# A change to a kernel

A Trainium2 kernel in raw Bass. Each change is traced through the code before it is run; then its result is given, and at the end why.

## The inputs

From the reference program:

~~~python
D_MODEL = 1024
BATCH = 1
SEQ = 512
DEPTH = 2
CHUNK = 64
N_EVEN = (DEPTH + 1) // 2
N_ODD = DEPTH // 2
EPS = 1e-6
LN_EPS = 1e-5
ROPE_THETA = 10000.0
CONV_DIM = D_MODEL
CONV_WIDTH = 31
RWKV_HEAD = 64
RWKV_HEADS = D_MODEL // RWKV_HEAD
RWKV_DIM = RWKV_HEADS * RWKV_HEAD
LORA_DIM = 64
GN_EPS = 64e-5
ATT_HEADS = 16
ATT_HEAD_DIM = 128
ATT_DIM = ATT_HEADS * ATT_HEAD_DIM
IDX_HEADS = 8
IDX_HEAD_DIM = 64
TOPK_MAX = 256
Q_BLOCK = 128
EVEN_SIZES = (CONV_DIM, CONV_DIM, CONV_DIM,
              RWKV_DIM, RWKV_DIM, RWKV_DIM,
              LORA_DIM, LORA_DIM, RWKV_DIM)
EVEN_COLS = sum(EVEN_SIZES)
EVEN_OUT = CONV_DIM + RWKV_DIM
ODD_SIZES = (ATT_DIM, ATT_HEAD_DIM, ATT_HEAD_DIM,
             IDX_HEADS * IDX_HEAD_DIM, IDX_HEAD_DIM, IDX_HEADS,
             ATT_DIM)
ODD_COLS = sum(ODD_SIZES)
DEPTH_2 = 1
PLE_DIM = 256
D_MIX = D_MODEL
CONV_WIDTH_2 = D_MIX // 2
CONV_HEADS = 8
POOL_WIDTH = D_MIX - CONV_WIDTH_2
POOL_WINDOWS = (2, 4, 8, 16)
CONV_K = 3
def setup_inputs(seed=0):
    out = dict(first_inputs(seed))
    for name, value in second_inputs(seed + 1).items():
        if name != "x":
            out[name + "_2"] = value
    return out
def setup_inputs(seed=0):
    import zlib
    import numpy as np
    out = dict(_drawn_inputs(seed))
    spreads = {}
    factors = {'rwkv_w_up': 2.894, 'g_ple_2': 7.796}
    for name, (base, spread) in spreads.items():
        noise = np.random.default_rng([zlib.crc32(name.encode()), seed]).standard_normal(out[name].shape)
        drawn = base * np.exp(spread * noise) if base else spread * noise
        out[name] = __import__('jax').numpy.asarray(drawn.astype(out[name].dtype))
    for name, factor in factors.items():
        out[name] = (out[name] * factor).astype(out[name].dtype)
    return out
~~~

## The kernel

This version passes the check below. Parts that the changes do not touch are left out, as marked.

~~~python
# ... lines 1 to 3 stand in the diff
import concourse.bass as bass
from concourse import mybir
ALU = mybir.AluOpType
ACT = mybir.ActivationFunctionType
AX = mybir.AxisListType
F32 = mybir.dt.float32
F32R = mybir.dt.float32r
BF16 = mybir.dt.bfloat16
U32 = mybir.dt.uint32
I32 = mybir.dt.int32
D = 1024
S = 512
KT = 8
CH = 4
# ... lines 18 to 24 stand in the diff
NSP = 3
NUNITS = 48 + 57 + 16 + 40 + 16 + 16 + 1 + 8 + 16 + 256 + 8 + 2
TWO_PI = 2.0 * math.pi
MAGIC = 12582912.0
NEG = -1e30
VECS = [
# ... lines 31 to 34 left out
    ("pool_s", 4), ("conv_w2", 12), ("inv128", 1), ("inv64", 1), ("sgn128", 1), ("sgn64", 1),
]
VOFF = {}
_at = 0
for _n, _w in VECS:
    VOFF[_n] = (_at, _w)
    _at += _w
NVEC = _at
class Eng:
    def __init__(self, sem):
        self.sem, self.n, self.q, self.seen = sem, 0, [], {}
    def wait(self, *toks):
        for t in toks:
            if t is None or not t:
                continue
            if isinstance(t, list):
                self.wait(*t)
                continue
            k, (sem, v) = t[0].name, t
            if self.seen.get(k, 0) < v:
                self.seen[k] = v
                self.q.append((sem, v))
    def __call__(self, f, *a, w=(), inc=True, **k):
        self.wait(*w)
        self.q.append((f, a, k, (self.sem, 1) if inc else None))
        if inc:
            self.n += 1
        return (self.sem, self.n)
    def dma(self, f, dst, src, sem, w=()):
        self.wait(*w)
        self.q.append((f, (dst, src), {}, (sem[0], 16)))
        sem[1] += 16
        return (sem[0], sem[1])
    def last(self):
        return (self.sem, self.n)
    def play(self, eng):
        for x in self.q:
            if len(x) == 2:
                eng.wait_ge(x[0], x[1])
            else:
                f, a, k, inc = x
# ... lines 76 to 78 left out
                if inc is not None:
                    ins.then_inc(inc[0], inc[1])
class Slots:
    def __init__(self, aps):
        self.free = [(ap, []) for ap in aps]
    def take(self):
        assert self.free, "no free slot"
        return self.free.pop(0)
    def give(self, slot, *toks):
        self.free.append((slot[0], list(toks)))
def build(nc, t):
    order = []
    with ExitStack() as ctx:
        def sb(name, shape, dt=F32):
            return ctx.enter_context(nc.sbuf_tensor(name, shape, dt))
        def sem(name):
            return ctx.enter_context(nc.semaphore(name))
        V, A, G, T, Y = (Eng(sem(n)) for n in ("s_dve", "s_act", "s_pool", "s_pe", "s_sp"))
        dve, act, pool, pe, sp = nc.vector, nc.scalar, nc.gpsimd, nc.tensor, nc.sync
        banks = Slots([ctx.enter_context(nc.psum_tensor(f"ps{i}", [128, 512], F32))[:, :]
                       for i in range(8)])
        xT = sb("xT", [128, KT, S])
        hT = sb("hT", [128, 2, KT, S], F32R)
        wsp = sb("wsp", [128, NSP, 2, 1024], F32R)
        wsl = [Slots([wsp[:, i, :, :] for i in range(NSP)])]
        ringt = sb("ring", [128, RING, 1024])
        vec = sb("vec", [128, NVEC])
        mod = sb("mod", [128, 2, 24])
        cond = sb("cond", [128, 8])
        gsc = sb("gsc", [128, 2, 8])
        omka = sb("omka", [128, 8])
        ident = sb("ident", [128, 128])
        ones = sb("ones", [128, 128])
        bones = sb("bones", [128, 128])
        small = sb("small", [128, 8, 64])
        tmp = Slots([])
        def col(name, m=0):
            return vec[:, VOFF[name][0] + m:VOFF[name][0] + m + 1]
        class Phase:
            count = 0
            def __init__(self, ntmp):
                Phase.count += 1
                self.ctx, self.id, self.n, self.ntmp = ExitStack(), Phase.count, 0, ntmp
            def __call__(self, n, dt=F32):
                self.n += 1
                nm = f"p{self.id}_{self.n}"
                return self.ctx.enter_context(nc.sbuf_tensor(nm, [128, n], dt))[:, :]
            def temps(self):
                tmp.free = [(self(512), []) for _ in range(self.ntmp)]
            def leave(self, quiet=True):
                if quiet:
                    fence()
                self.ctx.close()
        def fence():
            toks = [e.last() for e in (V, A, G, T)]
            for e in (V, A, G, T, Y):
                e.wait(*toks)
        s_const = [sem("s_const"), 0]
        c_tok = Y.dma(sp.dma_start, vec[:, :], t["vec"][:, :], s_const)
        c_tok = Y.dma(sp.dma_start, ident[:, :], t["ident"][:, :], s_const)
        c_tok = Y.dma(sp.dma_start, ones[:, :], t["ones"][:, :], s_const)
        c_tok = Y.dma(sp.dma_start, bones[:, :], t["bones"][:, :], s_const)
        s_x = [sem("s_x"), 0]
        ring_sem = [[sem(f"s_w{i}"), 0] for i in range(RING)]
        st = {"loaded": 0, "used": 0, "split": 0, "hl": {}, "tok": {}, "ahead": 1, "pool": False}
# ... lines 144 to 146 left out
        def load_next(*w):
            n = st["loaded"]
            if n >= NUNITS:
                return
            slot = n % RING
            Y.wait(*w)
            s_, v_ = ring_sem[slot]
            Y.q.append((sp.dma_start, (ringt[:, slot, :], source), {"unit": n}, (s_, 16)))
            ring_sem[slot][1] += 16
            st["tok"][n] = (s_, v_ + 16)
            st["loaded"] += 1
        for _ in range(RING):
            load_next()
        x_tok = Y.dma(sp.dma_start, xT[:, :, :], t["xT"].rearrange("(k p) s -> p k s", p=128), s_x)
        def unit(name, u):
            n = st["used"]
            assert n == st["split"], "split ahead"
            order.append((name, u))
            st["used"] += 1
            st["split"] += 1
            return ringt[:, n % RING, :].rearrange("p (k m) -> p k m", m=128), st["tok"][n]
        def split_next():
            n = st["split"]
            if n >= NUNITS:
                return
            hl = wsl[0].take()
            raw = ringt[:, n % RING, :]
            a = A(act.activation, hl[0][:, 0, :], raw, ACT.Copy, w=[st["tok"][n], hl[1]])
            E, e = (G, pool) if st["pool"] else (V, dve)
            v = E(e.tensor_tensor, hl[0][:, 1, :], raw, hl[0][:, 0, :].bitcast(F32), ALU.subtract, w=[a])
            load_next(a, v)
            st["hl"][n] = (hl, v)
            st["split"] += 1
        def unit_hl(name, u, nxt=True):
            n = st["used"]
            if st["split"] == n:
                split_next()
            order.append((name, u))
            st["used"] += 1
            while nxt and st["split"] <= n + st["ahead"] and st["split"] not in UNSPLIT:
                split_next()
            hl, v = st["hl"].pop(n)
            return hl, hl[0].rearrange("p a (k m) -> p a k m", m=128), v
        def mm3(out, W, R, first=True, last=True, inc=True):
            T(pe.matmul, out, W[0], R[0], start=first, stop=False, inc=False)
            T(pe.matmul, out, W[0], R[1], start=False, stop=False, inc=False)
            return T(pe.matmul, out, W[1], R[0], start=False, stop=last, inc=inc)
        def split(src, hi, lo, w):
            a = A(act.activation, hi, src, ACT.Copy, w=w)
            return V(dve.tensor_tensor, lo, src, hi.bitcast(F32), ALU.subtract, w=[a])
        def proj_steps(name, u, rhs, out):
            hl, W, tok = unit_hl(name, u)
            b = banks.take()
            T.wait(tok, b[1])
            for k in range(8):
                r = mm3(b[0], (W[:, 0, k, :], W[:, 1, k, :]), (rhs[:, 0, k, :], rhs[:, 1, k, :]),
                        first=(k == 0), last=(k == 7), inc=(k == 7))
# ... lines 204 to 207 left out
        def proj(name, u, rhs, w=(), first=True, last=True, bank=None, nxt=True, wk=None):
            hl, W, tok = unit_hl(name, u, nxt)
            b = bank or banks.take()
            T.wait(tok, *w, *([b[1]] if first else []))
            for k in range(8):
                if wk:
                    T.wait(wk[k])
                r = mm3(b[0], (W[:, 0, k, :], W[:, 1, k, :]), (rhs[:, 0, k, :], rhs[:, 1, k, :]),
                        first=first and k == 0, last=last and k == 7, inc=(k == 7))
            wsl[0].give(hl, r)
            return b, r
# ... lines 219 to 221 left out
        def norm_stat(src, w):
            b = banks.take()
            for k in range(KT):
                q = tmp.take()
                a = A(act.activation, q[0], src[:, k, :], ACT.Square, w=[w[k], q[1]])
                r = T(pe.matmul, b[0], ones[:, :], q[0], start=(k == 0), stop=(k == 7), w=[a, b[1], c_tok])
                tmp.give(q, r)
            m = tmp.take()
            v = V(dve.tensor_scalar, m[0], b[0], 1.0 / D, 1e-6, ALU.mult, ALU.add, w=[r, m[1]])
            banks.give(b, v)
            return m, rsqrt(m[0], v)
        def norm_T(src, dst, g, shift=None, w=(), stat=None):
            m, v = stat or norm_stat(src, w)
            h_free = T.last()
            toks, late = [], []
            if dst is None:
                for k in range(KT):
                    toks.append(V(dve.scalar_tensor_tensor, out=src[:, k, :], in0=src[:, k, :],
                                  scalar=g[:, k:k + 1], in1=m[0], op0=ALU.mult, op1=ALU.mult, w=[v, w[k]]))
                tmp.give(m, toks[-1])
                return toks
            def low(k, x, a):
                if shift is None:
                    v2 = V(dve.tensor_tensor, dst[:, 1, k, :], x[0], dst[:, 0, k, :].bitcast(F32),
                           ALU.subtract, w=[a])
                else:
                    v2 = V(dve.scalar_tensor_tensor, out=dst[:, 1, k, :], in0=x[0], scalar=shift[:, k:k + 1],
                           in1=dst[:, 0, k, :].bitcast(F32), op0=ALU.add, op1=ALU.subtract, w=[a])
                tmp.give(x, v2)
                toks.append(v2)
            for k in range(KT):
                x = tmp.take()
                v2 = V(dve.scalar_tensor_tensor, out=x[0], in0=src[:, k, :], scalar=g[:, k:k + 1],
                       in1=m[0], op0=ALU.mult, op1=ALU.mult, w=[v, w[k] if w else None, x[1]])
                if shift is None:
                    a = A(act.activation, dst[:, 0, k, :], x[0], ACT.Copy, w=[v2, h_free])
                else:
                    a = A(act.activation, dst[:, 0, k, :], x[0], ACT.Identity, bias=shift[:, k:k + 1],
                          w=[v2, h_free])
                late.append((k, x, a))
                if k >= 2:
                    low(*late.pop(0))
            tmp.give(m, v2)
            for z in late:
                low(*z)
            return toks
        def split_all(src, w, free):
            a = [A(act.activation, hT[:, 0, k, :], src[:, k, :], ACT.Copy, w=[w[k], free]) for k in range(8)]
            return [V(dve.tensor_tensor, hT[:, 1, k, :], src[:, k, :], hT[:, 0, k, :].bitcast(F32), ALU.subtract,
                      w=[a[k]]) for k in range(8)]
        def residual(b, r, m, gate=None):
            if gate is None:
                v = V(dve.tensor_tensor, xT[:, m, :], b[0], xT[:, m, :], ALU.add, w=[r])
            else:
                v = V(dve.scalar_tensor_tensor, out=xT[:, m, :], in0=b[0], scalar=gate,
# ... lines 277 to 328 stand in the diff
        wl = ar(512)
        lup = ar(1024)
        msk = ar(512, mybir.dt.uint8)
        lvl = ar(128).rearrange("p (l n) -> p l n", l=1)
        lvh = ar(6 * 64).rearrange("p (l n) -> p l n", l=6)
        PP = ar(CH * 129).rearrange("p (c n) -> p c n", c=CH)
# ... lines 335 to 337 left out
        Bes, Khs = Slots([ar(512)]), Slots([ar(512)])
        bons = Slots([ar(512) for _ in range(3)])
        sets = Slots([{"KR": ar(1024).rearrange("p (c a n) -> p c a n", c=CH, a=2), "dd": ar(CH),
# ... lines 341 to 351 left out
        s_rc = [sem("s_rc"), 0]
# ... lines 353 to 358 left out
        V(dve.memset, abk[1], 0.0, w=[h_toks])
# ... lines 360 to 377 left out
        def conv(m, inp):
# ... lines 379 to 391 left out
            y_toks.append(tk)
        def shifted(name, u, mu_col, out, res, w=()):
            o = []
            yield from proj_steps(name, u, hT, o)
            b, r = o
            z = zs.take()
            a = A(act.activation, z[0][:, 1:], b[0], ACT.Copy, w=[r, z[1], z0])
            banks.give(b, a)
            d = tmp.take()
            g = G(pool.tensor_tensor, d[0], z[0][:, 0:S], z[0][:, 1:], ALU.subtract, w=[a, d[1]])
            v = V(dve.scalar_tensor_tensor, out=out, in0=d[0], scalar=mu_col, in1=z[0][:, 1:],
                  op0=ALU.mult, op1=ALU.add, w=[g, w])
            tmp.give(d, v)
            zs.give(z, v)
            res.append(v)
        res = []
        for _ in shifted("ein", 48, col("mu_l"), wl, res):
            pass
        v = res[0]
        wl_tok = A(act.activation, wl[0:64, :], wl[0:64, :], ACT.Tanh, w=[v])
        def prep(c, out):
            s = sets.take()
# ... lines 414 to 420 left out
            yield from shifted("ein", 24 + c, col("mu_r", c), r_[0], res, w=[r_[1]])
# ... lines 422 to 474 left out
            v2 = V(dve.reciprocal, PP[:, :, 0:1], p4[:, :, 63:64], w=[v])
# ... lines 476 to 483 left out
            KR = d["KR"]
            f4 = lambda ap: ap.rearrange("p (c n) -> p c n", c=CH)
            g1 = G(pool.tensor_tensor, KR[:, :, 0, :], f4(kk[0]), PP[:, :, 0:128], ALU.mult, w=[v, tkk, sw])
# ... lines 487 to 489 left out
            V.wait(g1)
# ... lines 491 to 506 left out
            for src, dst, tk_ in ((v_[0], "Vt", tv), (Be[0], "Bt", vB), (Kh[0], "Kt", vK)):
                b = banks.take()
                T.wait(tk_, b[1])
# ... lines 510 to 521 left out
        def invert(c, inp):
            d = inp["s"][0]
            KR = d["KR"]
# ... lines 525 to 529 left out
            T.wait(inp["tok"])
            ev = []
            for e in range(2):
                p = slice(64 * e, 64 * e + 64)
                for dst, lhs in ((AB, Be), (AK, Kh)):
                    for cc in range(0, CH, 2):
                        b = banks.take()
                        T.wait(b[1])
# ... lines 538 to 550 left out
            def turn(e, w):
                b = banks.take()
                T.wait(b[1], w)
# ... lines 554 to 570 left out
            for l in range(1, 7):
# ... lines 572 to 574 left out
                for e in range(2):
                    b = banks.take()
                    T.wait(b[1], toks[e], ev)
# ... lines 578 to 586 left out
                for e in range(2):
                    b = banks.take()
                    T.wait(b[1], p1[e])
# ... lines 590 to 603 left out
        def solve(c, inp):
            s = inp["s"]
            d = s[0]
            KR = d["KR"]
# ... lines 608 to 610 left out
            T.wait(ev)
            ts = V(dve.memset, Sbd, 0.0, w=[st2["y"]])
            by = banks.take()
            T.wait(by[1])
            for q in range(CH):
                b = banks.take()
                T.wait(b[1], ts, toks[0], toks[1])
# ... lines 618 to 626 left out
                T.wait(b[1], a)
# ... lines 628 to 634 left out
                T.wait(a)
                b = None
                if q < CH - 1:
                    b = banks.take()
                    T.wait(b[1])
# ... lines 640 to 643 left out
                for e in range(2):
                    ye = yo[64 * e:64 * e + 64, :]
                    T(pe.matmul, ye, Sbd[:, 64 * e:64 * e + 64], KR[:, q, 1, :], start=True, stop=False, inc=False)
                    T(pe.matmul, ye, SA[:, 64 * e:64 * e + 64], AB[:, e, q, 1, :], start=False, stop=False,
                      inc=False)
# ... lines 649 to 695 left out
        s_yb = [[sem(f"s_yb{i}"), 0] for i in range(8)]
# ... lines 697 to 708 left out
        o = [{} for _ in range(8)]
        ag_toks = []
        s_ag = [[sem(f"s_ag{i}"), 0] for i in range(8)]
        def conv_gate(tiles):
            for m in tiles:
                o = []
                yield from proj_steps("ein", 16 + m, hT, o)
                b, r = o
                x = tmp.take()
                a = A(act.activation, x[0], b[0], ACT.Silu, w=[r, x[1]])
                banks.give(b, a)
                tk = Y.dma(sp.dma_start, t["yd"][16 + m], x[0], s_ag[m], w=[a])
# ... lines 721 to 726 stand in the diff
            if i >= 2:
                gens.append((solve(i - 2, o[i - 2]), 24, 0.0, 1.0))
            if i <= 8:
                gens += [(invert(i - 1, o[i - 1]), 24, 0.0, 1.0), (conv(i - 1, ui), 31, 0.0, 0.97)]
            if i <= 7:
                gens += [(prep(i, o[i]), 26, 0.0, 0.9), (conv_in(i, ui), 8, 0.5, 1.0)]
            if i == 8:
# ... lines 734 to 742 stand in the diff
        yc = ar(4096).rearrange("p (k s) -> p k s", k=8)
        yb = ar(4096).rearrange("p (k s) -> p k s", k=8)
# ... lines 745 to 768 stand in the diff
            a2 = A(act.activation, q[0], yc[:, m, :], ACT.Square, w=[vs[m], q[1]])
            r = T(pe.matmul, b[0], ones[:, :], q[0], start=(m == 0), stop=(m == 7), w=[a2, b[1]])
            tmp.give(q, r)
        v = V(dve.tensor_scalar, mu[0], b[0], 1.0 / D, 1e-5, ALU.mult, ALU.add, w=[r, vs])
        banks.give(b, v)
# ... lines 774 to 783 stand in the diff
            ya_toks.append(G(pool.tensor_tensor, yc[:, m, :], yc[:, m, :], ag[:, m, :], ALU.mult, w=[a, ag_tok]))
        tmp.give(mu, v)
        h_toks = split_all(yc, ya_toks, r)
        x_toks = []
        for m in range(8):
            b, r = proj("eout", 2 * m, hT, wk=h_toks)
            v = V(dve.scalar_tensor_tensor, out=xT[:, m, :], in0=b[0], scalar=mod[:, 0, 16 + m:17 + m],
# ... lines 791 to 841 stand in the diff
            m, n = tmp.take(), tmp.take()
            v1 = V(dve.tensor_tensor, m[0], b[0], cosT, ALU.mult, w=[r, m[1], tt])
            V.wait(n[1])
            for p in range(0, 128, h):
                q = p + h if (p // h) % 2 == 0 else p - h
                v2 = V(dve.tensor_tensor, n[0][p:p + h, :], b[0][q:q + h, :], sinT[q:q + h, :], ALU.mult)
            banks.give(b, v2)
            g = G(pool.tensor_tensor, out, m[0], n[0], ALU.add, w=[v1, v2, w])
# ... lines 850 to 873 stand in the diff
        T.wait(tok, b[1])
        for q in range(4):
            for k in range(8):
                r = mm3(b[0][:, q * 8:q * 8 + 8],
                        [hT[:, i, k, q * 128:(q + 1) * 128] for i in range(2)], [W[:, i, k, 0:8] for i in range(2)],
                        first=(k == 0), last=(k == 7), inc=(k == 7))
        wsl[0].give(hl, r)
        wi = ar(32)
        wi_tok = A(act.activation, wi, b[0][:, 0:32], ACT.Copy, scale=8.0 ** -0.5, w=[r])
        banks.give(b, wi_tok)
        qi = ar(2048).rearrange("p (k s) -> p k s", k=4)
        qi_toks = []
# ... lines 886 to 902 stand in the diff
            v = None
            for h in range(8):
                e = h % 2
                b = banks.take()
                r = T(pe.matmul, b[0], qi[64 * e:64 * e + 64, h // 2, blk * 128:(blk + 1) * 128],
# ... lines 908 to 911 left out
                wc = wi[:, blk * 8 + h:blk * 8 + h + 1]
                if h == 0:
                    v = V(dve.tensor_scalar, acc[0], x[0], wc, None, ALU.mult, w=[a, wi_tok, acc[1]])
                else:
# ... lines 916 to 922 stand in the diff
            v = V(dve.tensor_tensor, acc[0], acc[0], x[0], ALU.add, w=[v, v2])
            cur = acc[0]
            for i in range(16):
                v = V(dve.max, m8, cur, w=[v, m8_free])
# ... lines 927 to 929 left out
            v = V(dve.tensor_tensor, x[0], x[0], val[0], ALU.mult, w=[v])
            v = V(dve.tensor_scalar, selb[:, blk, :], x[0], -1.0, -NEG, ALU.add, ALU.mult, w=[v])
            sel_toks.append(v)
# ... lines 933 to 948 stand in the diff
            evs = []
            Ps = []
            ready = []
            def normed(x):
                p, c4, a = x
                v = V(dve.reciprocal, c4[0][:, 3:4], c4[0][:, 2:3], w=[a])
                ready.append(A(act.activation, p[0], p[0], ACT.Copy, scale=c4[0][:, 3:4], w=[v]))
                sms.give(c4, ready[-1])
# ... lines 957 to 963 stand in the diff
                      w=[r, p[1], c4[1], sel_toks[blk]])
                banks.give(b, v)
                v = V(dve.tensor_scalar, c4[0][:, 1:2], c4[0][:, 0:1], -SC, None, ALU.mult, w=[v])
                a = A(act.activation, p[0], p[0], ACT.Exp, scale=SC, bias=c4[0][:, 1:2],
                      accum_out=c4[0][:, 2:3], w=[v])
                Ps.append((p, c4, a))
                if blk:
                    normed(Ps[blk - 1])
            normed(Ps[3])
            qTs.give(qT, r)
            yield
            for blk in range(4):
                p = Ps[blk][0]
                g = ready[blk]
                b = banks.take()
                T.wait(b[1], g)
                for s in range(4):
                    r = T(pe.transpose, b[0][:, s * 128:(s + 1) * 128], p[0][:, s * 128:(s + 1) * 128],
                          ident[:, :], inc=(s == 3))
                tmp.give(p, r)
                dst = PT[0][:, :, blk * 128:(blk + 1) * 128]
                srcb = b[0].rearrange("p (s q) -> p s q", s=4)
                if blk % 2:
                    e = V(dve.tensor_copy, dst, srcb, w=[r, PT[1]])
                else:
                    e = A(act.activation, dst, srcb, ACT.Copy, w=[r, PT[1]])
                banks.give(b, e)
# ... lines 991 to 1005 stand in the diff
            next(g)
            if old:
                next(old)
            nxt = {}
            if h < 15:
                q_part(h + 1, nxt)
            if old:
                next(old, None)
            old = g
        next(old)
        next(old, None)
        st["pool"] = False
        for half in range(2):
            h_toks = split_all(og[:, 8 * half:8 * half + 8, :], [og_toks[8 * half + k] for k in range(8)], T.last())
            x_toks = []
            for m in range(8):
# ... lines 1022 to 1027 stand in the diff
        f_toks = norm_T(xT, None, vec[:, o:o + 8], w=x_toks)
        o = VOFF["g_mix"][0]
        h_toks = norm_T(xT, hT, vec[:, o:o + 8], w=f_toks)
        ym = ar(4096).rearrange("p (k s) -> p k s", k=8)
        PADL = 16
        zp = [ar(S + 2 * PADL) for _ in range(3)]
        icnt = ar(2048).rearrange("p (g s) -> p g s", g=4)
        s_ic = [sem("s_ic"), 0]
        ic_tok = Y.dma(sp.dma_start, icnt, t["icnt"].rearrange("g s -> (g s)").partition_broadcast(128), s_ic)
# ... lines 1037 to 1094 left out
        W, tok = unit("pool", 0)
# ... lines 1096 to 1103 left out
        h_toks = split_all(ym, ymt, r)
        x_toks = []
# ... lines 1106 to 1109 left out
        h_toks = norm_T(xT, hT, vec[:, o:o + 8], w=x_toks)
# ... lines 1111 to 1114 left out
        s_zd = [[sem(f"s_zd{i}"), 0] for i in range(2)]
# ... lines 1116 to 1127 left out
        ar = Phase(4)
# ... lines 1129 to 1131 left out
        s_ks = [sem("s_ks"), 0]
# ... lines 1133 to 1161 left out
        for hp in range(16):
# ... lines 1163 to 1167 left out
            T.wait(a, b[1], ks_tok)
# ... lines 1169 to 1178 left out
        for blk in range(4):
# ... lines 1180 to 1224 left out
            T.wait(b[1], v)
# ... lines 1226 to 1239 left out
        ar = Phase(0)
        TB = 16
        iom = ar(128 * TB, BF16).rearrange("p (n t) -> p n t", t=TB)
        s_io = [sem("s_io"), 0]
# ... lines 1244 to 1247 left out
        stages = Slots([(ar(128 * TG), [sem(f"s_st{i}"), 0]) for i in range(2)])
# ... lines 1249 to 1252 left out
        for blk in range(S // TG):
            stg = stages.take()
            sview = stg[0][0].rearrange("p (j t) -> p j t", t=TG)
            for tb in range(TG // TB):
# ... lines 1257 to 1266 left out
                T.wait(v)
                for t4 in range(TB // 4):
                    b = banks.take()
                    T.wait(b[1])
# ... lines 1271 to 1286 left out
        Y.wait(gd_toks, pre)
        st["pool"] = False
        st["ahead"] = 4
        ar = Phase(5)
# ... lines 1291 to 1293 left out
        wsl[0].free = keep + [(more[:, i, :, :], []) for i in range(5)]
        NC = 128 // JC
        gch = [(ar(JC * S), [sem(f"s_g{i}"), 0]) for i in range(2)]
        agb = [ar(2 * JC * S, F32R).rearrange("p (a j s) -> p a j s", a=2, j=JC) for _ in range(2)]
        gfree = [[], []]
        afree = [[], []]
        gl = {}
        zch = [(ar(JC * S).rearrange("p (j s) -> p j s", j=JC), [sem(f"s_z{i}"), 0]) for i in range(2)]
# ... lines 1302 to 1336 left out
        def v_part(c):
# ... lines 1338 to 1340 left out
            x_toks = []
            for dt in range(8):
                b = banks.take()
                T.wait(b[1])
                for j in range(JC):
                    T.wait(us_[j][2], ag_t[c][j])
                    W = us_[j][1]
                    r = mm3(b[0], (W[:, 0, dt, :], W[:, 1, dt, :]),
                            (agb[c % 2][:, 0, j, :], agb[c % 2][:, 1, j, :]),
                            first=(j == 0), last=(j == JC - 1), inc=(j == JC - 1))
                x_toks.append(residual(b, r, dt))
                if dt % 2 == 0 and c < NC - 1 and st["split"] < st["used"] + 4:
                    split_next()
            for j in range(JC):
                wsl[0].give(us_[j][0], r)
            afree[c % 2] = [r]
            return x_toks
        run((z_part(0), 4))
        for c in range(NC):
            if c + 1 < NC:
                run((z_part(c + 1), 4))
                if c + 2 < NC:
                    load_g(c + 2)
# ... lines 1364 to 1401 stand in the diff
        block = ctx.enter_context(nc.Block())
        @block.sync
        def _(eng):
            Y.play(eng)
        @block.scalar
        def _(eng):
            A.play(eng)
        @block.vector
        def _(eng):
            V.play(eng)
        @block.gpsimd
        def _(eng):
            G.play(eng)
        @block.tensor
        def _(eng):
# ... lines 1417 to 1449 left out
def kernel(x, c, positions, ada_w, ada_b, norm_g, final_g, even_w_in, even_w_out, conv_w, conv_vec,
# ... lines 1451 to 1464 left out
    inv = lambda d: (np.float32(10000.0) ** (-np.arange(0, d, 2, dtype=np.float32) / np.float32(d))).astype(np.float32)
# ... lines 1466 to 1510 left out
    t["yd"] = nc.dram_tensor("yd", [24, 128, 512], F32, kind="Internal").ap()
# ... lines 1512 to 1516 left out
~~~

## The check

Each version is built for the chip and then run in the instruction-level simulator with its race detector on. The run must end, and the outputs must be finite and agree with the reference within bounds. A version can fail by a data race, a semaphore race, a deadlock, NaN or inf, wrong values, a read of memory that it has not written, or a refusal by the build. The simulator fills memory that was never written with NaN and refuses most reads of bytes that still belong to an earlier tile. The race detector takes semaphore waits and drains, with what follows from them, as order. Queue order serves between TensorE's matmuls and transposes, except in the row-tile case below; on another engine it does not order a compute instruction's write after an earlier compute instruction's read, whatever the distance. It also counts as data races, when nothing orders them, two engines on one PSUM bank and 32-partition quadrant, reads included; two matmuls from different row tiles of one tiling mode into one bank and quadrant; and two Pool instructions in which different Q7 cores both read or both write the same 16 partitions, the cores being counted from each operand's start partition. A wait on an engine's compute instruction covers its earlier compute instructions. Most reads of SBUF or PSUM bytes last written under another tensor's name are refused, padding included.

## Change 1, to the kernel above

~~~diff
--- before.py
+++ after.py
@@ -1,3 +1,4 @@
+import itertools
 import math
 from contextlib import ExitStack
 import numpy as np
@@ -18,7 +19,7 @@
 JC = 4
 TG = 64
 RING = 3
-UNSPLIT = [*range(24), *range(81, 105), 193, 482, 483, 484]
+UNSPLIT = [193, 474, 475, 484]
 TAPS = 31
 NPRE = 10
 NTMP = 12
@@ -277,52 +278,58 @@
                       in1=xT[:, m, :], op0=ALU.mult, op1=ALU.add, w=[r])
             banks.give(b, v)
             return v
-        row = small[:, :, :].rearrange("p a n -> p (a n)")
-        rfree = [[]]
-        def modulation(l, out):
-            bc = banks.take()
-            T.wait(cond_tok, bc[1])
-            for g in range(6):
-                b = banks.take()
-                T.wait(b[1])
-                for kp in range(4):
-                    n = st["used"]
-                    _, tok = unit("ada", 24 * l + 4 * g + kp)
-                    W = ringt[:, n % RING, :].rearrange("p (i n) -> p i n", i=2)
-                    for i in range(2):
-                        k = 2 * kp + i
-                        r = T(pe.matmul, b[0][0:1, :], cond[:, k:k + 1], W[:, i, :], start=(k == 0),
-                              stop=(k == 7), w=[tok], inc=(i == 1))
-                    load_next(r)
-                a = A(act.activation, row[0:1, :], b[0][0:1, :], ACT.Copy, w=[r, rfree[0]])
-                banks.give(b, a)
-                T.wait(a)
-                for i in range(4):
-                    m = 4 * g + i
-                    r = T(pe.matmul, bc[0][:, m:m + 1], row[0:1, i * 128:(i + 1) * 128], ones[0:1, 0:1],
-                          start=True, stop=True, inc=(i == 3))
-                rfree[0] = [r]
-                yield
-            b = bc
-            o = VOFF[f"ada_b{l}"][0]
-            v = V(dve.tensor_tensor, mod[:, l, :], b[0][:, 0:24], vec[:, o:o + 24], ALU.add, w=[r, c_tok])
+        mod_toks = {0: [], 1: []}
+        def mod_part(l, g):
+            b = banks.take()
+            T.wait(cond_tok, b[1])
+            for kp in range(4):
+                hl, _, tok = unit_hl("ada", 24 * l + 4 * g + kp, nxt=False)
+                W = hl[0].rearrange("p a (i n) -> p a i n", i=2)
+                T.wait(tok)
+                for i in range(2):
+                    k = 2 * kp + i
+                    r = mm3(b[0][0:1, :], (condh[:, 0, k:k + 1], condh[:, 1, k:k + 1]), (W[:, 0, i, :], W[:, 1, i, :]),
+                            first=(k == 0), last=(k == 7), inc=(i == 1))
+                wsl[0].give(hl, r)
+                if st["split"] == st["used"] and st["split"] not in UNSPLIT:
+                    split_next()
+                if kp < 3:
+                    yield
+            row = tmp.take()
+            a = A(act.activation, row[0][0:1, :], b[0][0:1, :], ACT.Copy, w=[r, row[1]])
+            banks.give(b, a)
+            b = banks.take()
+            T.wait(a, b[1])
+            for i in range(4):
+                r = T(pe.matmul, b[0][:, i:i + 1], row[0][0:1, i * 128:(i + 1) * 128], ones[0:1, 0:1],
+                      start=True, stop=True, inc=(i == 3))
+            tmp.give(row, r)
+            o = VOFF[f"ada_b{l}"][0] + 4 * g
+            v = V(dve.tensor_tensor, mod[:, l, 4 * g:4 * g + 4], b[0][:, 0:4], vec[:, o:o + 4], ALU.add,
+                  w=[r, c_tok])
             banks.give(b, v)
-            o = VOFF[f"norm_g{l}"][0]
-            v = V(dve.scalar_tensor_tensor, out=gsc[:, l, :], in0=mod[:, l, 8:16], scalar=1.0,
-                  in1=vec[:, o:o + 8], op0=ALU.add, op1=ALU.mult, w=[v])
-            out.append(v)
+            if g == 3:
+                o = VOFF[f"norm_g{l}"][0]
+                v = V(dve.scalar_tensor_tensor, out=gsc[:, l, :], in0=mod[:, l, 8:16], scalar=1.0,
+                      in1=vec[:, o:o + 8], op0=ALU.add, op1=ALU.mult, w=[v])
+            mod_toks[l].append(v)
+            yield
         cond_tok = A(act.activation, cond[:, :], vec[:, 0:8], ACT.Silu, w=[c_tok])
+        condh = sb("condh", [128, 2, 8], F32R)
+        a = A(act.activation, condh[:, 0, :], cond[:, :], ACT.Copy, w=[cond_tok])
+        cond_tok = V(dve.tensor_tensor, condh[:, 1, :], cond[:, :], condh[:, 0, :].bitcast(F32), ALU.subtract,
+                     w=[a])
         oka = VOFF["k_a"][0]
         V(dve.tensor_scalar, omka[:, :], vec[:, oka:oka + 8], -1.0, 1.0, ALU.mult, ALU.add, w=[c_tok])
-        m_tok = []
-        g0 = modulation(0, m_tok)
-        next(g0)
         ar = Phase(11)
         ar.temps()
+        for _ in mod_part(0, 0):
+            pass
         stat = norm_stat(xT, [x_tok] * 8)
-        for _ in g0:
-            pass
-        h_toks = norm_T(xT, hT, gsc[:, 0, :], mod[:, 0, 0:8], w=[m_tok] * 8, stat=stat)
+        for g in range(1, 4):
+            for _ in mod_part(0, g):
+                pass
+        h_toks = norm_T(xT, hT, gsc[:, 0, :], mod[:, 0, 0:8], w=[mod_toks[0]] * 8, stat=stat)
         us = Slots([ar(S + TAPS - 1) for _ in range(2)])
         zs = Slots([ar(S + 1) for _ in range(2)])
         ycs = Slots([(ar(512), [sem(f"s_yc{i}"), 0]) for i in range(2)])
@@ -721,6 +728,7 @@
                 tmp.give(x, tk)
                 ag_toks.append(tk)
                 yield
+        mods = itertools.chain(*(mod_part(l, g) for l, g in ((0, 4), (0, 5), *((1, g) for g in range(6)))))
         run((prep(0, o[0]), 26), (conv_in(0, ui), 8))
         for i in range(1, 10):
             gens = []
@@ -734,9 +742,14 @@
                 gens.append((conv_gate(range(3)), 12, 0.1, 1.0))
             if i == 9:
                 gens.append((conv_gate(range(3, 8)), 20, 0.0, 1.0))
+            if i <= 8:
+                gens.append((itertools.islice(mods, 4), 4, 0.05, 1.0))
             run(*gens)
         st["pool"] = False
         ar.leave()
+        ar_t = Phase(0)
+        posf, pcol, pcr, cidr = ar_t(512), ar_t(4), ar_t(4), ar_t(512)
+        tab = {"128": (ar_t(512), ar_t(512)), "64": (ar_t(512), ar_t(512))}
         ar = Phase(8)
         ar.temps()
         xr = ar(4096).rearrange("p (k s) -> p k s", k=8)
@@ -745,24 +758,67 @@
         ag = ar(4096).rearrange("p (k s) -> p k s", k=8)
         s_yr = [[sem(f"s_yr{i}"), 0] for i in range(3)]
         Y.wait(y_toks, yb_toks, ag_toks)
+        yb_tok = Y.dma(sp.dma_start, yb, t["yd"][8:16].rearrange("k p s -> p k s"), s_yr[1])
         y_tok = Y.dma(sp.dma_start, yc, t["yd"][0:8].rearrange("k p s -> p k s"), s_yr[0])
-        yb_tok = Y.dma(sp.dma_start, yb, t["yd"][8:16].rearrange("k p s -> p k s"), s_yr[1])
         x_tok = Y.dma(sp.dma_start, xr, t["xT"].rearrange("(k p) s -> p k s", p=128), s_x)
         ag_tok = Y.dma(sp.dma_start, ag, t["yd"][16:24].rearrange("k p s -> p k s"), s_yr[2])
-        m_tok = []
-        g1 = modulation(1, m_tok)
-        for _ in range(3):
-            next(g1)
+        tabs = {}
+        cid = []
+        def rope_tables():
+            posi = tmp.take()
+            s_p = [sem("s_p"), 0]
+            ptok = Y.dma(sp.dma_start, posi[0].bitcast(I32), t["positions"].partition_broadcast(128), s_p,
+                         w=[posi[1]])
+            ptok2 = Y.dma(sp.dma_start, pcr.bitcast(I32), t["pcol"][:, :], s_p)
+            v = V(dve.tensor_copy, posf, posi[0].bitcast(I32), w=[ptok2])
+            C1 = 6.28125
+            C2 = float(np.float32(np.round((TWO_PI - C1) * 2 ** 21) / 2 ** 21))
+            C3 = float(TWO_PI - C1 - C2)
+            for nm, inv, sgn in (("128", "inv128", "sgn128"), ("64", "inv64", "sgn64")):
+                ang, n = tmp.take(), tmp.take()
+                cosT, sinT = tab[nm]
+                v = V(dve.tensor_scalar, ang[0], posf, col(inv), None, ALU.mult, w=[v, ang[1]])
+                v = V(dve.tensor_scalar, n[0], ang[0], 1.0 / TWO_PI, None, ALU.mult, w=[v, n[1]])
+                v = V(dve.tensor_scalar, n[0], n[0], MAGIC, None, ALU.add, w=[v])
+                v = V(dve.tensor_scalar, n[0], n[0], -MAGIC, None, ALU.add, w=[v])
+                for cst in (C1, C2, C3):
+                    v = V(dve.scalar_tensor_tensor, out=ang[0], in0=n[0], scalar=-cst, in1=ang[0],
+                          op0=ALU.mult, op1=ALU.add, w=[v])
+                v = V(dve.tensor_scalar, ang[0], ang[0], 3.1415925, -3.1415925, ALU.min, ALU.max, w=[v])
+                a = A(act.activation, sinT, ang[0], ACT.Sin, w=[v])
+                vs = V(dve.tensor_scalar, sinT, sinT, col(sgn), None, ALU.mult, w=[a])
+                v = V(dve.tensor_scalar, ang[0], ang[0], math.pi / 2, None, ALU.add, w=[a])
+                v = V(dve.tensor_scalar, n[0], ang[0], math.pi, -TWO_PI, ALU.is_gt, ALU.mult, w=[v])
+                v = V(dve.tensor_tensor, ang[0], ang[0], n[0], ALU.add, w=[v])
+                v = V(dve.tensor_scalar, ang[0], ang[0], 3.1415925, -3.1415925, ALU.min, ALU.max, w=[v])
+                a = A(act.activation, cosT, ang[0], ACT.Sin, w=[v])
+                tmp.give(ang, a)
+                tmp.give(n, v)
+                tabs[nm] = (cosT, sinT, [a, vs])
+            v = V(dve.tensor_scalar, posi[0].bitcast(I32), posi[0].bitcast(I32), 6, None,
+                  ALU.arith_shift_right, w=[v])
+            v = V(dve.tensor_copy, cidr, posi[0].bitcast(I32), w=[v])
+            tmp.give(posi, v)
+            v = V(dve.tensor_scalar, pcr.bitcast(I32), pcr.bitcast(I32), 6, None, ALU.arith_shift_right, w=[v, ptok2])
+            cid.append(V(dve.tensor_copy, pcol, pcr.bitcast(I32), w=[v]))
+        h_toks = split_all(yb, [yb_tok] * 8, T.last())
+        def eout_b(m):
+            b, r = proj("eout", 2 * m + 1, hT, wk=h_toks)
+            v = V(dve.scalar_tensor_tensor, out=xr[:, m, :], in0=b[0], scalar=mod[:, 0, 16 + m:17 + m],
+                  in1=xr[:, m, :], op0=ALU.mult, op1=ALU.add, w=[r, x_tok, mod_toks[0]])
+            banks.give(b, v)
+            return r
+        for m in range(3):
+            eout_b(m)
         b = banks.take()
         for m in range(8):
             r = T(pe.matmul, b[0], ones[:, :], yc[:, m, :], start=(m == 0), stop=(m == 7), w=[y_tok, b[1]])
         mu = tmp.take()
         a = A(act.activation, mu[0], b[0], ACT.Copy, scale=1.0 / D, w=[r, mu[1]])
         banks.give(b, a)
-        h_toks = split_all(yb, [yb_tok] * 8, r)
         vs = [V(dve.tensor_tensor, yc[:, m, :], yc[:, m, :], mu[0], ALU.subtract, w=[a, y_tok]) for m in range(8)]
-        for _ in g1:
-            pass
+        eout_b(3)
+        eout_b(4)
         b = banks.take()
         for m in range(8):
             q = tmp.take()
@@ -774,10 +830,8 @@
         vr = rsqrt(mu[0], v)
         ya_toks = []
         for m in range(8):
-            b, r = proj("eout", 2 * m + 1, hT, wk=h_toks)
-            v = V(dve.scalar_tensor_tensor, out=xr[:, m, :], in0=b[0], scalar=mod[:, 0, 16 + m:17 + m],
-                  in1=xr[:, m, :], op0=ALU.mult, op1=ALU.add, w=[r, x_tok])
-            banks.give(b, v)
+            if m < 3:
+                r = eout_b(5 + m)
             v = V(dve.tensor_tensor, yc[:, m, :], yc[:, m, :], mu[0], ALU.mult, w=[vr])
             a = A(act.activation, yc[:, m, :], yc[:, m, :], ACT.Silu, scale=col("ln_w", m),
                   bias=col("ln_b", m), w=[v])
@@ -791,51 +845,14 @@
                   in1=xr[:, m, :], op0=ALU.mult, op1=ALU.add, w=[r])
             banks.give(b, v)
             x_toks.append(v)
-        h_toks = norm_T(xT, hT, gsc[:, 1, :], mod[:, 1, 0:8], w=[[x, m_tok] for x in x_toks])
+            if m == 0:
+                rope_tables()
+        st["pool"] = True
+        h_toks = norm_T(xT, hT, gsc[:, 1, :], mod[:, 1, 0:8], w=[[x, mod_toks[1]] for x in x_toks])
         ar.leave()
         ar = Phase(14)
         ar.temps()
         og = ar(8192).rearrange("p (k s) -> p k s", k=16)
-        tabs = {}
-        posf = ar(512)
-        posi = tmp.take()
-        s_p = [sem("s_p"), 0]
-        ptok = Y.dma(sp.dma_start, posi[0].bitcast(I32), t["positions"].partition_broadcast(128), s_p,
-                     w=[posi[1]])
-        pcol = ar(4)
-        pcr = ar(4)
-        ptok2 = Y.dma(sp.dma_start, pcr.bitcast(I32), t["pcol"][:, :], s_p)
-        v = V(dve.tensor_copy, posf, posi[0].bitcast(I32), w=[ptok2])
-        C1 = 6.28125
-        C2 = float(np.float32(np.round((TWO_PI - C1) * 2 ** 21) / 2 ** 21))
-        C3 = float(TWO_PI - C1 - C2)
-        for nm, inv, sgn in (("128", "inv128", "sgn128"), ("64", "inv64", "sgn64")):
-            ang, n, cosT, sinT = tmp.take(), tmp.take(), ar(512), ar(512)
-            v = V(dve.tensor_scalar, ang[0], posf, col(inv), None, ALU.mult, w=[v, ang[1]])
-            v = V(dve.tensor_scalar, n[0], ang[0], 1.0 / TWO_PI, None, ALU.mult, w=[v, n[1]])
-            v = V(dve.tensor_scalar, n[0], n[0], MAGIC, None, ALU.add, w=[v])
-            v = V(dve.tensor_scalar, n[0], n[0], -MAGIC, None, ALU.add, w=[v])
-            for cst in (C1, C2, C3):
-                v = V(dve.scalar_tensor_tensor, out=ang[0], in0=n[0], scalar=-cst, in1=ang[0],
-                      op0=ALU.mult, op1=ALU.add, w=[v])
-            v = V(dve.tensor_scalar, ang[0], ang[0], 3.1415925, -3.1415925, ALU.min, ALU.max, w=[v])
-            a = A(act.activation, sinT, ang[0], ACT.Sin, w=[v])
-            vs = V(dve.tensor_scalar, sinT, sinT, col(sgn), None, ALU.mult, w=[a])
-            v = V(dve.tensor_scalar, ang[0], ang[0], math.pi / 2, None, ALU.add, w=[a])
-            v = V(dve.tensor_scalar, n[0], ang[0], math.pi, -TWO_PI, ALU.is_gt, ALU.mult, w=[v])
-            v = V(dve.tensor_tensor, ang[0], ang[0], n[0], ALU.add, w=[v])
-            v = V(dve.tensor_scalar, ang[0], ang[0], 3.1415925, -3.1415925, ALU.min, ALU.max, w=[v])
-            a = A(act.activation, cosT, ang[0], ACT.Sin, w=[v])
-            tmp.give(ang, a)
-            tmp.give(n, v)
-            tabs[nm] = (cosT, sinT, [a, vs])
-        cidr = ar(512)
-        v = V(dve.tensor_scalar, posi[0].bitcast(I32), posi[0].bitcast(I32), 6, None,
-              ALU.arith_shift_right, w=[v])
-        v = V(dve.tensor_copy, cidr, posi[0].bitcast(I32), w=[v])
-        tmp.give(posi, v)
-        v = V(dve.tensor_scalar, pcr.bitcast(I32), pcr.bitcast(I32), 6, None, ALU.arith_shift_right, w=[v, ptok2])
-        cid_tok = V(dve.tensor_copy, pcol, pcr.bitcast(I32), w=[v])
         def rope(b, r, tab, out, w=()):
             cosT, sinT, tt = tabs[tab]
             h = int(tab) // 2
@@ -850,24 +867,8 @@
             tmp.give(m, g)
             tmp.give(n, g)
             return g
-        st["pool"] = True
-        kT = ar(512)
-        b, r = proj("oin", 16, hT, wk=h_toks)
-        k_tok = rope(b, r, "128", kT)
-        hl, W, tok = unit_hl("oin", 17)
-        b = banks.take()
-        T.wait(tok, b[1])
-        for q in range(4):
-            for k in range(8):
-                r = mm3(b[0][:, q * 128:(q + 1) * 128],
-                        [hT[:, i, k, q * 128:(q + 1) * 128] for i in range(2)], [W[:, i, k, :] for i in range(2)],
-                        first=(k == 0), last=(k == 7), inc=(k == 7))
-        wsl[0].give(hl, r)
-        Vs = ar(512).rearrange("p (s n) -> p s n", s=4)
-        v_tok = A(act.activation, Vs.rearrange("p s n -> p (s n)"), b[0], ACT.Copy, w=[r])
-        banks.give(b, v_tok)
         kiT = ar(512)
-        b, r = proj("oin", 22, hT)
+        b, r = proj("oin", 22, hT, wk=h_toks)
         ki_tok = rope(b, r, "64", kiT)
         hl, W, tok = unit_hl("oin", 23)
         b = banks.take()
@@ -886,17 +887,40 @@
         for m in range(4):
             b, r = proj("oin", 18 + m, hT)
             qi_toks.append(rope(b, r, "64", qi[:, m, :]))
+        kT = ar(512)
+        Vs = ar(512).rearrange("p (s n) -> p s n", s=4)
+        kv = {}
+        def key_part():
+            b, r = proj("oin", 16, hT)
+            kv["k"] = rope(b, r, "128", kT)
+        def value_part():
+            hl, W, tok = unit_hl("oin", 17)
+            b = banks.take()
+            T.wait(tok, b[1])
+            for q in range(4):
+                for k in range(8):
+                    r = mm3(b[0][:, q * 128:(q + 1) * 128],
+                            [hT[:, i, k, q * 128:(q + 1) * 128] for i in range(2)],
+                            [W[:, i, k, :] for i in range(2)],
+                            first=(k == 0), last=(k == 7), inc=(k == 7))
+            wsl[0].give(hl, r)
+            kv["v"] = A(act.activation, Vs.rearrange("p s n -> p (s n)"), b[0], ACT.Copy, w=[r])
+            banks.give(b, kv["v"])
         selb = ar(2048).rearrange("p (b s) -> p b s", b=4)
         m8 = ar(8)
         sel_toks = []
-        gate_units = list(range(16))
         og_toks = {}
-        def gate_proj():
-            if gate_units:
-                m = gate_units.pop(0)
-                b, r = proj("oin", 24 + m, hT)
-                og_toks[m] = A(act.activation, og[:, m, :], b[0], ACT.Silu, w=[r])
-                banks.give(b, og_toks[m])
+        def gate_proj(m):
+            b, r = proj("oin", 24 + m, hT)
+            og_toks[m] = A(act.activation, og[:, m, :], b[0], ACT.Silu, w=[r])
+            banks.give(b, og_toks[m])
+        qTs = Slots([ar(512) for _ in range(2)])
+        nxt = {}
+        def q_part(h, out):
+            b, r = proj("oin", h, hT)
+            qT = qTs.take()
+            out["q"] = (qT, rope(b, r, "128", qT[0], w=[qT[1]]))
+        fill = [key_part, value_part, *(lambda m=m: gate_proj(m) for m in range(16)), lambda: q_part(0, nxt)]
         m8_free = []
         for blk in range(4):
             acc, val = tmp.take(), tmp.take()
@@ -916,7 +940,7 @@
                     v = V(dve.scalar_tensor_tensor, out=acc[0], in0=x[0], scalar=wc, in1=acc[0],
                           op0=ALU.mult, op1=ALU.add, w=[a, v])
                 tmp.give(x, v)
-            v2 = V(dve.tensor_scalar, val[0], cidr, pcol[:, blk:blk + 1], None, ALU.is_le, w=[cid_tok, val[1]])
+            v2 = V(dve.tensor_scalar, val[0], cidr, pcol[:, blk:blk + 1], None, ALU.is_le, w=[cid, val[1]])
             v = V(dve.tensor_tensor, acc[0], acc[0], val[0], ALU.mult, w=[v, v2])
             x = tmp.take()
             v2 = V(dve.tensor_scalar, x[0], val[0], -1.0, -NEG, ALU.add, ALU.mult, w=[v2, x[1]])
@@ -933,16 +957,11 @@
             tmp.give(acc, v)
             tmp.give(val, v)
             tmp.give(x, v)
-            for _ in range(4):
-                gate_proj()
+            for _ in range((4, 4, 5, 6)[blk]):
+                fill.pop(0)()
         SC = 128 ** -0.5
-        qTs = Slots([ar(512) for _ in range(2)])
         PTs = Slots([ar(2048).rearrange("p (s q) -> p s q", s=4) for _ in range(2)])
         sms = Slots([small[:, i, 0:4] for i in range(8)])
-        def q_part(h, out):
-            b, r = proj("oin", h, hT)
-            qT = qTs.take()
-            out["q"] = (qT, rope(b, r, "128", qT[0], w=[qT[1]]))
         def attend(h, inp):
             qT, q_tok = inp["q"]
             PT = PTs.take()
@@ -957,7 +976,7 @@
             for blk in range(4):
                 b = banks.take()
                 r = T(pe.matmul, b[0], qT[0][:, blk * 128:(blk + 1) * 128], kT, start=True, stop=True,
-                      w=[b[1], q_tok, k_tok])
+                      w=[b[1], q_tok, kv["k"]])
                 p, c4 = tmp.take(), sms.take()
                 v = V(dve.tensor_tensor_reduce, out=p[0], in0=b[0], in1=selb[:, blk, :], scale=1.0,
                       scalar=-3e38, op0=ALU.add, op1=ALU.max, accum_out=c4[0][:, 0:1],
@@ -991,15 +1010,13 @@
                 evs.append(e)
             yield
             b = banks.take()
-            T.wait(b[1], evs, v_tok)
+            T.wait(b[1], evs, kv["v"])
             for s in range(4):
                 r = T(pe.matmul, b[0], Vs[:, s, :], PT[0][:, s, :], start=(s == 0), stop=(s == 3), inc=(s == 3))
             PTs.give(PT, r)
             v = V(dve.tensor_tensor, og[:, h, :], b[0], og[:, h, :], ALU.mult, w=[r, og_toks[h]])
             banks.give(b, v)
             og_toks[h] = v
-        nxt = {}
-        q_part(0, nxt)
         old = None
         for h in range(16):
             g = attend(h, nxt)
@@ -1022,6 +1039,7 @@
                 b, r = proj("oout", 2 * m + half, hT, wk=h_toks)
                 x_toks.append(residual(b, r, m, gate=mod[:, 1, 16 + m:17 + m]))
         ar.leave()
+        ar_t.leave(False)
         ar = Phase(14)
         ar.temps()
         o = VOFF["final_g"][0]
@@ -1364,38 +1382,39 @@
             vlast = v_part(c)
         st["ahead"] = 1
         o = VOFF["g_ple"][0]
-        h_toks = norm_T(xT, hT, vec[:, o:o + 8], w=vlast)
-        ar.leave()
-        ar = Phase(8)
-        ar.temps()
-        wsl[0].free = [x for x in wsl[0].free if x[0].tensor.name == "wsp"]
-        gp = ar(4096).rearrange("p (k s) -> p k s", k=8)
-        pT = ar(1024).rearrange("p (k s) -> p k s", k=2)
-        p_tok = Y.dma(sp.dma_start, pT, t["pT"].rearrange("(k p) s -> p k s", p=128), s_ic)
-        gp_t = []
-        x_toks = []
-        for m in range(8):
-            b, r = proj("pleg", m, hT, wk=h_toks)
-            gp_t.append(A(act.activation, gp[:, m, :], b[0], ACT.Sigmoid, w=[r]))
-            banks.give(b, gp_t[-1])
+        m = norm_stat(xT, vlast)
+        gp = [z[0][:, j, :] for z in zch for j in range(JC)]
+        pT = gch[0][0][:, 0:1024].rearrange("p (k s) -> p k s", k=2)
+        p_tok = Y.dma(sp.dma_start, pT, t["pT"].rearrange("(k p) s -> p k s", p=128), s_ic, w=[gfree[0]])
+        pj = []
         for u in range(2):
             W, tok = unit("plep", u)
             for i in range(4):
-                m = 4 * u + i
                 b = banks.take()
                 T.wait(tok, b[1], p_tok)
                 for k in range(2):
                     r = T(pe.matmul, b[0], W[:, 2 * i + k, :], pT[:, k, :], start=(k == 0), stop=(k == 1),
                           inc=(k == 1))
-                v = V(dve.tensor_tensor, gp[:, m, :], b[0], gp[:, m, :], ALU.mult, w=[r, gp_t[m]])
-                banks.give(b, v)
-                v = V(dve.tensor_tensor, xT[:, m, :], xT[:, m, :], gp[:, m, :], ALU.add, w=[v])
-                x_toks.append(v)
+                a = A(act.activation, gp[4 * u + i], b[0], ACT.Copy, w=[r])
+                banks.give(b, a)
+                pj.append(a)
             load_next(r)
+        h_toks = norm_T(xT, hT, vec[:, o:o + 8], w=vlast, stat=m)
+        x_toks = []
+        for m in range(8):
+            b, r = proj("pleg", m, hT, wk=h_toks)
+            y = tmp.take()
+            a = A(act.activation, y[0], b[0], ACT.Sigmoid, w=[r, y[1]])
+            banks.give(b, a)
+            v = V(dve.tensor_tensor, gp[m], gp[m], y[0], ALU.mult, w=[a, pj[m]])
+            tmp.give(y, v)
+            x_toks.append(V(dve.tensor_tensor, xT[:, m, :], xT[:, m, :], gp[m], ALU.add, w=[v]))
         o = VOFF["g_final"][0]
         f_toks = norm_T(xT, None, vec[:, o:o + 8], w=x_toks)
         s_out = [sem("s_out"), 0]
-        o_tok = Y.dma(sp.dma_start, t["out"].rearrange("(k p) s -> p k s", p=128), xT[:, :, :], s_out, w=f_toks)
+        for m in range(4):
+            o_tok = Y.dma(sp.dma_start, t["out"].rearrange("(k p) s -> p k s", p=128)[:, 2 * m:2 * m + 2, :],
+                          xT[:, 2 * m:2 * m + 2, :], s_out, w=[f_toks[2 * m + 1]])
         Y.wait(o_tok)
         assert st["used"] == len(order)
         ctx.callback(ar.ctx.close)
~~~

### Trace

1. Hunks in order.
 - `UNSPLIT` becomes `[193, 474, 475, 484]`.
 - `modulation` becomes `mod_part(l, g)`: split F32R weights, new `condh`, a tmp slot for the row, two banks in turn.
 - Parts g=0..3 of l=0 run first; the other eight run inside the mixing loop through `islice(mods, 4)`.
 - `ar_t` holds the rope tables, `posf`, `pcol`, `pcr`, `cidr`; `rope_tables()` moves into Phase(8).
 - The `eout` odd units move before and between the LN steps.
 - Keys, values, gates and the first query go into `fill`.
 - The tail runs `plep` before `pleg`, in `zch` and `gch[0]`; the output goes out in four DMAs.

2. Unit numbering. NUNITS = 48+57+16+40+16+16+1+8+16+256+8+2 = 484. The ada and ein units total 105, eout ends at 120, oin at 160, oout at 176, sixteen more end at 192, so pool is 193. The 256 end at 473. The tail now takes plep as 474 and 475, pleg as 476 to 483. The list matches.

3. Can `split_next` in `v_part`, which does not test UNSPLIT, run into 474? Its guard is `c < NC - 1 and st["split"] < st["used"] + 4`, with NC = 32. After `v_part(30)` takes its units only the four of `v_part(31)` are unused, so used is 470 and splitting stops at 474. In `v_part(31)` the guard is off, and `unit_hl` with `nxt=False` splits nothing past its own unit. `unit("plep", 0)` therefore meets `n == st["split"]`. Loaded is 477 there; `load_next(r)` refills slot 477 % 3 = 474 % 3 = 0 after its matmuls. Unit 476 is split on demand.

4. Weight slots, NSP = 3. `mod_part` uses `nxt=False`, gives its slot before each yield, then splits one only when `split == used`. With prep and conv_in each holding one `hl` and one split ahead, three are out; a mod step consumes the ahead one, returns it and takes one again. The count stays at three. At i=8 and 9 conv_gate projects in place of prep and conv_in. `take` is not refused here.

5. Does the chain finish? Each part yields at kp = 0, 1, 2 and once at its end: 4 yields. Eight parts give 32; i = 1..8 with `islice(mods, 4)` gives 32, and the work precedes each last yield. So g = 4, 5 of l=0 and all of l=1 are emitted before Phase(8), provided `run`, whose body is left out, drains its generators.

6. Banks and temps. A mod part holds one bank across its yields, in place of none earlier; the row slot is taken and given within one step. The held counts in `solve`, `invert` and `prep` lie partly in lines left out. The printed ones (`by` plus one in solve, about one each in invert and prep) give around four, five with the mod bank, out of eight. This is a remaining risk, not a finding.

7. Operands of `mod_part`. `condh` is written by ScalarE (hi) and VectorE (lo) as F32R, like `hT`; `T.wait(cond_tok, b[1])` covers the VectorE token, which itself waited on ScalarE. The stationary is one column, K=128, and the output is [1,512], one bank. The PSUM page of the Trainium skill says a `first_mm` clears bits over the bank and the written quadrants; other groups are in other banks, so interleaving does not break the sum. The four row matmuls write disjoint columns of a second bank, each one-shot, so clearing bits leaves data. K=1 keeps one row tile. A one-column float32r stationary has no stated ban.

8. `mod` and `gsc` order. For l=0, `norm_T` gets `mod_toks[0]` with four tokens; shift uses columns 0..7 (g=0,1), and gsc uses 8..15 at g==3 after `w=[v]`, which covers g=2. ScalarE reads the bias after `v2`, later than those writes. `eout_b` waits `mod_toks[0]`, now holding all six, for columns 16..23. Layer 1 waits `mod_toks[1]` in `norm_T`; the later `residual` gate is on VectorE, which already waited.

9. Phase(8) memory. `ar_t` adds six 2048-byte tensors and two of 16 bytes, about 12.3 KB. Temps 16 KiB plus four 16 KiB buffers give 80 KiB; the fixed tensors (xT 16, hT 32, wsp 24, ring 12 KiB, a few more) are about 90 KiB. The sum is near 183 KiB, under 208. Phase(14) loses what `ar_t` holds, so its total stays. The stack closes in order: `ar`, then `ar_t.leave(False)` right after a fence.

10. Can `ar_t` be written while stores from Phase(11) still read those bytes? `fence` omits DMAs, but `Y.wait(y_toks, yb_toks, ag_toks)` precedes every new load. `posf` waits `ptok2`, the tables follow `posf`, and ScalarE starts with `yb_tok`. Closed. `ptok2` is 32 on `s_p`, so both position loads have landed.

11. `eout` reorder. `eout_b` uses the `yb` `h_toks`; the last call, `eout_b(7)` at m=2, is before the name is rebound. `split_all(yc, ya_toks, r)` carries that call's r, so hT is not overwritten early. The later read of `xr` by VectorE waits a matmul that waited the newer VectorE tokens of `split_all`, so the read after write has semaphore order, as the VectorE page requires.

12. `rope_tables` at m=0 holds three of eight temps, passes `posi[1]`, `ang[1]`, `n[1]`, and its names are local. Consumers wait `tt`, and `cid` is a list that `wait` unpacks.

13. `fill` has 2+16+1 = 19 entries; pops are 4+4+5+6 = 19. `q_part(0, nxt)` runs before `nxt` is rebound, `kv` is filled at block 0, and attention waits `kv["k"]` and `kv["v"]`.

14. Tail. Is `gp` written into `zch` while it is still read? The ScalarE write waits a plep matmul that follows TensorE's waits on every `ag_t`, including `ag_t[31]`. The readers of `zch` are left out; if they feed `agb`, they are done. `pT` waits `gfree[0]`, the same guard a reload of `gch[0]` would need, and no further `load_g` comes. Each `gp[m]` is fully written before `w=[a, pj[m]]`.

15. Held temps: m one, plus three x in `norm_T`, so four, if Phase(5) fills five. `stat=m` is passed before the loop rebinds `m`; `h_free = T.last()` covers the hT readers. xT is updated with `w=[v]`, a VectorE token later than the norm's reads; the Square reads were ordered through the statistic. The phase stays open, so the extra `more` slots remain valid.

16. Output. `f_toks[2 * m + 1]` covers chunk 2m, earlier on VectorE; `Y.wait(o_tok)` is 64, the full sum of four DMAs.

17. Weighing. The riskiest new access is the reuse of `zch` for `gp`; the `T.wait(us_[j][2], ag_t[c][j])` line orders it. The hidden counts of banks and temps in the mixing loop are next. No printed line fails, so the forecast is a pass.

Verdict before the run: it passes the check (chance of passing: 80 in 100).

### Result

The version read memory that it had not written, or went out of bounds.

~~~text
RuntimeError: Attempt to read data for sbuf tensor hT (id: 7) accessed memory that's uninitialized
~~~

## Trying a fix

The message says that an instruction reads bytes of `hT` that nothing has written. The first reader is `shifted("ein", 48, ...)`, whose `proj_steps` waits only `T.wait(tok, b[1])`. Before the change that unit was split on demand after `norm_T`, so its VectorE token covered the writes of `hT`. Now sixteen ada units come first, and the `split_next()` that `mod_part(0, 3)` runs after its last unit splits unit 16, the "ein" 48 unit, before `norm_T` is queued. Its token is therefore older than `h_toks`, and TensorE may start on an unwritten `hT`. The `memset` of `abk[1]` holds only VectorE. The repair makes TensorE wait for `h_toks` once, directly after `norm_T`; the other printed first readers of a new `hT` pass `wk=h_toks`.

~~~diff
--- before.py
+++ after.py
@@ -331,4 +331,5 @@
                 pass
         h_toks = norm_T(xT, hT, gsc[:, 0, :], mod[:, 0, 0:8], w=[mod_toks[0]] * 8, stat=stat)
+        T.wait(h_toks)
         us = Slots([ar(S + TAPS - 1) for _ in range(2)])
         zs = Slots([ar(S + 1) for _ in range(2)])
~~~

All eight tokens of `h_toks` are VectorE tokens behind the ScalarE writes of the high halves, so both halves stand before any projection reads them. The wait follows the statistic and modulation matmuls in TensorE's queue, on which `norm_T` depends, so it closes no cycle. It takes no slot, bank or byte. The build already got past its slot assertions. What remains is a second hidden fault, chiefly in the mixing loop or the tail's reuse of `zch`. Chance of passing: 85 in 100.

The patched version passed the check.

The pass confirms that the missing order was TensorE's wait for `norm_T`'s writes; the patched version was not run on a chip. The patch cures the fault and keeps the early split. Waiting for all eight tokens before k=0 gives up the per-k overlap that `wk[k]` allows in `proj`; the token before the change allowed none either. The earlier token was likely VectorE's and not GpSimd's; the printed text does not settle it, since the line that turns `st["pool"]` true there is left out. No other printed place needs it.

## Why change 1 failed

The deciding rule comes from the code's waits together with the Trainium skill's overview: engines run in parallel unless a semaphore stands between them. `proj_steps` has no wait for its moving operand, so these matmuls were protected only because the weight was split after `norm_T` had been queued.

The bank's token does not help. Nine banks were taken before, so the tenth is the second bank, given back by part 0, before `norm_T`. A chip has the same missing wait and could multiply stale bytes.

The trace in hindsight. No step visited `shifted("ein", 48, col("mu_l"), wl, res)`, the first printed reader of `hT` after the changed block. Step 8 followed `mod_toks[0]` into `norm_T` but did not ask what orders TensorE behind the writes of `hT`. Step 4 recorded that `mod_part` "then splits one only when `split == used`" and counted slots only, without asking which unit is split after part 3. Step 2 checked the totals but not that only 16 `ada` units now precede the first `ein` unit.

The printed code showed the gap: `proj_steps` takes no `wk`, unlike `proj`, and prints only `T.wait(tok, b[1])`. Step 17's "No printed line fails" was therefore false, and its choice of `zch` as the riskiest access missed the place; the patched version passed with that reuse unchanged.

To carry over. When a change lets a weight be split ahead of the step that writes the other matmul operand, check that some wait in TensorE's queue, at the matmul or before it, still covers the writes of that operand; a token that covered them only by being queued later no longer does.
